# A change to a kernel

A Trainium2 kernel in raw Bass. Each change is traced through the code before it is run; then its result is given, and at the end why.

## The inputs

From the reference program:

~~~python
D_MODEL = 1024
BATCH = 1
SEQ = 512
DEPTH = 2
DEC_BATCH = 8
DEC_SEQ = 8
PAST_LEN = 4096
PAGE_SIZE = 128
N_MIXERS = 2
N_LAYERS_A = (DEPTH + 1) // 2
N_LAYERS_B = DEPTH // 2
PLE_DIM = 256
CONV_W = 4
D_RNN = 1536
N_BLOCKS_A = 6
BLOCK_A = D_RNN // N_BLOCKS_A
LRU_C = 8.0
INNER_M = 2 * D_MODEL
N_HEADS_M = 4
HEAD_DIM_M = INNER_M // N_HEADS_M
QKV_BLOCK = 4
N_QKV_BLOCKS = INNER_M // QKV_BLOCK
CHUNK_M = 64
D_FF = ((8 * D_MODEL + 3 * 256 - 1) // (3 * 256)) * 256
EPS = 1e-6
kernel_name = "hybrid_rglru_mlstm_decoder_step"
~~~

The reference program's inputs, by name, type and shape:

~~~text
x_prompt: float32 [1, 512, 1024]
x_sample: float32 [8, 8, 1024]
state_rglru_conv: float32 [1, 8, 3, 1536]
state_rglru_h: float32 [1, 8, 1536]
state_mlstm_conv: float32 [1, 8, 3, 2048]
state_mlstm_C: float32 [1, 8, 4, 512, 512]
state_mlstm_n: float32 [1, 8, 4, 512]
state_mlstm_m: float32 [1, 8, 4]
p_prompt: float32 [2, 1, 512, 256]
p_sample: float32 [2, 8, 8, 256]
norm_mix: float32 [2, 1024]
norm_ffn: float32 [2, 1024]
norm_final: float32 [1024]
rg_w_in: float32 [1, 1024, 3072]
rg_conv_w: float32 [1, 4, 1536]
rg_conv_b: float32 [1, 1536]
rg_w_r: float32 [1, 6, 256, 256]
rg_b_r: float32 [1, 1536]
rg_w_i: float32 [1, 6, 256, 256]
rg_b_i: float32 [1, 1536]
rg_lambda: float32 [1, 1536]
rg_w_out: float32 [1, 1536, 1024]
ml_w_in: float32 [1, 1024, 4096]
ml_conv_w: float32 [1, 4, 2048]
ml_conv_b: float32 [1, 2048]
ml_w_q: float32 [1, 512, 4, 4]
ml_w_k: float32 [1, 512, 4, 4]
ml_w_v: float32 [1, 512, 4, 4]
ml_w_gates: float32 [1, 6144, 8]
ml_b_gates: float32 [1, 8]
ml_norm: float32 [1, 2048]
ml_w_out: float32 [1, 2048, 1024]
ffn_w_up: float32 [2, 1024, 5632]
ffn_w_down: float32 [2, 2816, 1024]
ple_w_proj: float32 [2, 256, 1024]
ple_w_gate: float32 [2, 1024, 1024]
ple_b_gate: float32 [2, 1024]
~~~

## The kernel

This version passes the check below. Parts that the changes do not touch are left out, as marked.

~~~python
import itertools
from contextlib import ExitStack, contextmanager
import concourse.bass as bass
from concourse import mybir
F32 = mybir.dt.float32
F32R = mybir.dt.float32r
ALU = mybir.AluOpType
ACT = mybir.ActivationFunctionType
ds = bass.ds
P = 128
D_MODEL, SEQ, DEC_B, DEC_S = 1024, 512, 8, 8
N_STOK = DEC_B * DEC_S
GROUP_T = N_STOK // 2
T = SEQ + N_STOK
HALF_T = T // 2
HALF_TP = SEQ - HALF_T
D_RNN, INNER, D_FF, PLE = 1536, 2048, 2816, 256
CONV_W, TAIL = 4, 3
HEADS, HD = 4, 512
CX, CR, CI, CF = D_MODEL // P, D_RNN // P, INNER // P, D_FF // P
GROUPS = [(0, 8), (8, 8), (16, 6)]
EPS = 1e-6
SEG = TAIL + DEC_S
XB0 = TAIL + SEQ
WPAD = XB0 + DEC_B * SEG
WCONV = WPAD - TAIL
HSEG = 1 + DEC_S
WSCAN = SEQ + DEC_B * HSEG
NEG = -1.0e30
TOTAL = 484
RING = 4
FIRST = 1
UNITS = 8
CSLOTS = 6
HALVES = 2 * UNITS * HEADS
FORMS = {"11": (0, 0, 0), "12": (0, 1, 0), "22": (0, 1, 1), "s3": (0, 0, 1), "s1": (1, 0, 0), "s2": (1, 1, 0), "s4": (1, 2, 0)}
PRODUCTS = [("11", "x11"), ("12", "x21"), ("s2", "t2"), ("s3", "t3"), ("s1", "t1"), ("s4", "x22"), ("22", "t4")]
T_FORMS = ("t1", "t2", "t3", "t4")
UP_JOBS = [(g, j) for g, (_, gn) in enumerate(GROUPS) for j in range(gn // 2)]
FFN_SLABS = sum(8 * (gn // 2) + 4 * (gn // 2) for _, gn in GROUPS)
FFN_FIRST = (84, 84 + FFN_SLABS + 20 + 96)
GROUP_FIRST = [sum(12 * (gn // 2) for _, gn in GROUPS[:g]) for g in range(len(GROUPS))]
def seven(g, j):
    return g > 0 or j > 1
SEVEN_JOBS = [gj for gj in UP_JOBS if seven(*gj)]
def seven_first(layer, g, j):
    return FFN_FIRST[layer] + GROUP_FIRST[g] + 8 * j
SUM_SLABS = {seven_first(layer, g, j) + k + 1 for layer in range(2) for g, j in SEVEN_JOBS for k in range(4)}
LAYER_SUM_SLABS = 4 * len(SEVEN_JOBS)
SEVEN_STARTS = [(2, 0, 1, 3, 6, 4, 5, 7), (7, 0, 1, 6, 5, 2, 3, 4), (0, 4, 5, 6, 7, 1, 2, 3)]
FIRST_ORDER = [(0, 1, 2, 3, 4, 5, 6), (0, 1, 2, 3, 4, 5, 6), (0, 3, 4, 5, 1, 2, 6)]
DOWN_BANKS = [((0, 1, 6, 7), (2, 3, 4, 5)), ((0, 1, 6, 7), (2, 3, 4, 5))]
def seven_number(layer, g, j):
    return layer * len(SEVEN_JOBS) + SEVEN_JOBS.index((g, j))
def seven_banks(g, j):
    a, b, c, d, e, f, k, x = SEVEN_STARTS[g]
    for _ in range(j - (2 if g == 0 else 0)):
        a, b, c, d, e, f, k, x = d, f, k, e, x, b, c, a
    return (a, b, c, d, e, f, k), (tuple(sorted((x, a))), (b, c))
HI_SLOTS, LO_SLOTS, RAW_SLOTS = (0, 1), (2, 3), (4, 5)
STATES_STORED = [16 * (1 + len(range(slot, HALVES, CSLOTS))) for slot in range(CSLOTS)]
UNIT_BANKS = (4, 5, 6, 7)
VECS_LOADED = 16 * 7
ROWS_LOADED = 16 * 8
STATE_JOBS = 2
RG_N = 6
RG_SLABS = 10 * RG_N
DVE_SLABS = 4 * (RG_N - 1)
OUT_SLABS = (11, 1, 6, 6)
OUT_AHEAD = (5, 1, 6, 6)
def rg_slabs(s):
    return 0 if s == 0 else 10 * s - 2
def xb_use(s):
    return 2 * s if s else 1
def g_use(s):
    return 2 * s + 1
def r_use(b):
    return 2 * b + 2
# ... lines 79 to 86 stand in the diff
        return [("v0", (4,)), ("v1", (5,)), ("v2", (6,)), ("v3", (7,)), ("v4", (0,)), ("qt", UNIT_BANKS), ("gates", (2, 3)),
                ("qs", (1,)), ("gate_rows", (2, 3)), ("kt", UNIT_BANKS), ("ks", (0,)), ("vs", (4, 5)), ("sc0", (2,)), ("st", (6, 7)), ("sc13", (3,)),
                ("cols", (0,)), ("sel0", (1,)), ("sel2", (0,)), ("sc2s", (1,)), ("u0", UNIT_BANKS),
                ("r0", (2,)), ("r1", (3,)), ("r2", (1,)), ("r3", (2,)), ("pv0", (3,)), ("u1", UNIT_BANKS), ("pv1", (1,))] \
            + [(name, {"ds": (2,), "pv2": (3,), "pv3": (1,), "den": (3,), "cp0": (1,), "hp": (3,), "cp1": (2,), "cp2": (2,), "cn": (1,),
# ... lines 92 to 98 stand in the diff
DONE = {(h, name): i + 1 for i, (h, name, _) in enumerate(PIECES)}
DIAG_USED = [max(DONE[h, name] for name in ("v4", "qt", "qs", "kt", "ks", "vs")) for h in range(HEADS)]
def at(h, name):
    return BANKS[h, name][0]
FREED = {(h, name, b): sum(b in banks for _, _, banks in PIECES[:i + 1])
         for i, (h, name, own) in enumerate(PIECES) for b in own}
PROBS_AT = [0, 512, 896, 1152, 1280]
TOKEN_TILES = [(i * P, min(P, T - i * P)) for i in range(-(-T // P))]
class Tally:
    looped = None
    def __init__(self, step=1):
        self.step, self.at, self.k, self.j, self.per = step, 0, 0, None, 0
    def adv(self, n=1):
        if self.j is None:
            assert Tally.looped is None, "a tally that the loop doesn't know"
            self.at += n
        else:
            self.k += n
        return self.now()
    def now(self):
        if self.j is None or not self.per:
            return (self.at + self.k) * self.step
        return self.j * (self.per * self.step) + (self.at + self.k) * self.step
def is_zero(count):
    return isinstance(count, int) and count == 0
@contextmanager
def loop(eng, n, per):
    with eng.Fori(0, n) as j:
        Tally.looped = per
        for t, p in per.items():
            t.j, t.per, t.k = j, p, 0
        yield j
        for t, p in per.items():
            assert t.k == p, (t.k, p)
            t.j, t.k, t.at = None, 0, t.at + p * n
        Tally.looped = None
def hybrid_trunk(nc, I, O):
    ctx = ExitStack()
    with ctx:
        def sb_in(stack, name, shape, dt=F32):
            return stack.enter_context(nc.sbuf_tensor(name, shape, dt))
        def sb(name, shape, dt=F32):
            return sb_in(ctx, name, shape, dt)
        credits = {}
        def sem(name, credit=0):
            s = ctx.enter_context(nc.semaphore(name))
            credits[id(s)] = credit
            return s
        waits_passed = {}
        def give_credit(eng, *sems):
            for s in sems:
                eng.nop().then_inc(s, credits[id(s)])
        def stand_alone(eng):
            if Tally.looped is not None:
                eng.sem_inc(waits_passed[id(eng)])
        X = sb("X", [P, CX, T])
        RSTD = sb("RSTD", [P, T])
        SQUARE_SUM = sb("SQUARE_SUM", [P, 2, T])
        SQUARES = sb("SQUARES", [P, 2, T])
        IDENT = sb("IDENT", [P, P])
        ONES = sb("ONES", [P, P])
        VECS1 = sb("VECS1", [P, P])
        VECS2 = sb("VECS2", [P, P])
        LAM8 = sb("LAM8", [P, 3, CR])
        EPS_COL = sb("EPS_COL", [P, 1])
        RSTD_COLS = sb("RSTD_COLS", [P, 8])
        RG_STATE_IN = sb("RG_STATE_IN", [P, CR + 2, 32])
        RG_STATE_OUT = sb("RG_STATE_OUT", [P, CR, 36])
        ML_CONV_IN = sb("ML_CONV_IN", [P, CI, 24])
        ML_CONV_OUT = sb("ML_CONV_OUT", [P, CI, 27])
# ... lines 169 to 227 left out
        with ExitStack() as p0:
# ... lines 229 to 232 left out
            XC_HI, XC_LO = sb_in(p0, "XC_HI", [P, 2, T], F32R), sb_in(p0, "XC_LO", [P, 2, T], F32R)
# ... lines 234 to 314 left out
        ps = ctx.enter_context(nc.psum_tensor("ps", [P, 8, 512], F32))
# ... lines 316 to 327 left out
        act_step, dve_step, pool_step = sem("act_step"), sem("dve_step"), sem("pool_step")
# ... lines 329 to 356 left out
        piece_done = sem("piece_done")
# ... lines 358 to 400 left out
        def _(sp):
# ... lines 402 to 496 left out
            def ple(layer):
                for m in range(4):
                    slab(w_slab(I["ple_w_proj"][layer], 0, slice(m * 256, m * 256 + 256)))
                with loop(sp, 2, {lo_t: 8}) as j:
                    for m in range(2):
                        for k in range(4):
                            slab(w_slab(I["ple_w_gate"][layer], k, ds(j * 512 + m * 256, 256)))
# ... lines 504 to 518 left out
            with loop(sp, 4, {lo_t: 8}) as j:
                for m in range(2):
                    for k in range(4):
                        slab(w_slab(ml_in, k, ds(j * 512 + m * 256, 256)))
# ... lines 523 to 544 left out
            def spread_rows(h):
                for name in ("den", "ds"):
                    bank = at(h - 1, name)
                    sp.wait_ge(bank_freed[bank], FREED[h - 1, name, bank])
                sp.wait_ge(piece_done, DONE[h - 1, "ds"])
# ... lines 550 to 579 left out
            for g in range(2):
# ... lines 581 to 583 left out
                with loop(sp, 2, {lo_t: 8}) as j:
                    for m in range(2):
                        for k in range(4):
                            slab(w_slab(ml_out, 4 * g + k, ds(j * 512 + m * 256, 256)))
# ... lines 588 to 617 left out
        def _(pool):
# ... lines 619 to 662 left out
            def rg_pads(c0):
                pool.tensor_copy(
                    XB_PAD[:, :, XB0:XB0 + DEC_B * SEG].rearrange("p m (b t) -> p m b t", b=DEC_B)[:, :, :, 0:TAIL],
                    RG_STATE_IN[:, ds(c0, 2), 0:24].rearrange("p m (b t) -> p m b t", b=DEC_B)).then_inc(pads_ready, 1)
# ... lines 667 to 717 left out
            def g_lo(j, dst_h, dst_l, src):
                pool.tensor_tensor(dst_l[:, ds(j * 2, 2), :], src[:, :, :], dst_h[:, ds(j * 2, 2), :].bitcast(F32),
# ... lines 720 to 837 left out
            def values_lo(h):
                pool.wait_ge(v_high, h + 1)
                if not h:
                    pool.wait_ge(piece_done, DONE[h, "pv3"])
# ... lines 842 to 863 left out
            def small_lo(j, dst_h, dst_l):
                pool.wait_ge(y_hi, ys.adv())
                pool.tensor_tensor(dst_l[:, ds(j, 2), :], GATED[:, :, :], dst_h[:, ds(j, 2), :].bitcast(F32),
# ... lines 867 to 887 left out
        def _(act):
# ... lines 889 to 917 left out
            def prep(c0, gain, hi, norm=True):
                act.wait_ge(x_ready, xr.adv())
                stand_alone(act)
                for m in range(2):
                    if gain is None:
                        ins = act.activation(hi[:, ds(c0 + m, 1), :], X[:, ds(c0 + m, 1), :], ACT.Copy)
                    else:
                        ins = act.activation(hi[:, ds(c0 + m, 1), :], X[:, ds(c0 + m, 1), :], ACT.Copy,
                                             scale=VECS1[:, ds(gain + c0 + m, 1)])
                ins.then_inc(xn_hi, 1)
                if norm:
# ... lines 929 to 932 left out
                    act.activation(SQUARES[:, :, :], X[:, ds(c0, 2), :], ACT.Square).then_inc(sq_ready, 1)
# ... lines 934 to 1143 left out
            def gate(s, c, bias):
                return act.activation(GATE[:, c].rearrange("p (h n) -> p h n", h=2), psv[:, s, c, :, 0:HALF_T], ACT.Sigmoid,
                                      bias=VECS2[:, ds(bias, 1)])
# ... lines 1147 to 1299 left out
            def sample_values(h, g):
                act.wait_ge(piece_done, DONE[h, f"n{g}"])
                act.activation(NUM_ROWS[:, g, :], ps[:, 0, :], ACT.Copy).then_inc(bank_freed[0], 1)
            def squares(h):
                act.wait_ge(bank_freed[at(h, "pv3")], FREED[h, "pv3", at(h, "pv3")])
# ... lines 1305 to 1315 left out
            def square_denominators(h):
                for name in ("den", "ds"):
# ... lines 1318 to 1320 left out
            def prompt_normaliser(h):
                bank = at(h, "cn")
                act.wait_ge(piece_done, DONE[h, "cn"])
# ... lines 1324 to 1332 left out
                act.wait_ge(bank_freed[bank], FREED[h, "nt", bank])
                act.activation(N_Q[:, :, :], XC[:, 4 * h:4 * h + 4, SEQ:T], ACT.Square).then_inc(squares_s, 1)
            def gains(m):
                for c in range(2 * m, 2 * m + 2):
                    ins = act.activation(A_HI[:, c, :], X[:, c, :], ACT.Copy, scale=VECS1[:, G_MIX + 8 + c:G_MIX + 9 + c])
                ins.then_inc(xn_hi, 1)
            query(0, 0)
            query(0, 1)
            act.wait_ge(piece_done, DONE[0, "gates"])
            for hf in range(2):
                act.activation(SUMS[:, hf * HALF_T:hf * HALF_T + HALF_T], ps[:, 2 + hf, 0:HALF_T], ACT.Copy).then_inc(bank_freed[2 + hf], 1)
            link(act.activation(ABS_F[:, 0:P], IDENT[0:HEADS, :], ACT.Exp))
            act.wait_ge(f_ready, 1)
            link(act.activation(ABS_F[:, :], F_ROW[:, :], ACT.Abs))
            link(act.activation(ABS_F[:, :], ABS_F[:, :], ACT.Exp, scale=-1.0))
            act.activation(ABS_F[:, :], ABS_F[:, :], ACT.Ln, bias=1.0).then_inc(ln_ready, 1)
            sample_columns(0, "ks", K_T)
            sample_columns(0, "qs", Q_T)
            bank = at(0, "ks")
            act.wait_ge(bank_freed[bank], FREED[0, "ks", bank])
            for g in range(2):
                t0 = SEQ + g * GROUP_T
                for c in range(4):
                    ins = act.activation(
                        K_TOKENS[:, g, c, :].rearrange("p (j r t) -> p j r t", j=4, r=4),
                        K_T[:, c, t0:t0 + GROUP_T].rearrange("p (j t) -> p j t", j=4).unsqueeze(2).broadcast_to([P, 4, 4, DEC_S]), ACT.Copy)
            ins.then_inc(k_stack_in, 1)
            values_hi(0)
            act.activation(ONES_R[:, :], ONES[:, :], ACT.Copy).then_inc(ones_ready, 1)
            act.wait_ge(t1_ready, 1)
            act.activation(EXP_ROW[:, :], M_ROW[:, :], ACT.Exp, scale=-1.0)
            act.activation(OLD_W_ROW[:, :], OLD_W_ROW[:, :], ACT.Exp)
            link(act.activation(KEY_W_ROW[:, :], KEY_W_ROW[:, :], ACT.Exp))
            for g in range(2):
                ins = act.activation(
                    KEY_W_STACK[:, g, :].rearrange("p (j r t) -> p j r t", j=4, r=4)[:, :, 0:3, :],
                    KEY_W_ROW[:, SEQ + g * GROUP_T:SEQ + g * GROUP_T + GROUP_T].rearrange("p (j t) -> p j t", j=4)
                    .unsqueeze(2).broadcast_to([HEADS, 4, 3, DEC_S]), ACT.Copy)
            ins.then_inc(rows_ready, 1)
            key_stack(0)
            for h in range(HEADS):
                if h == 0:
                    bank = at(0, "sel2")
                    act.wait_ge(piece_done, DONE[0, "sel2"])
                    act.activation(SAMPLE_ROWS[:, :, :], ps[:, bank, 0:3 * N_STOK].rearrange("p (k t) -> p k t", k=3), ACT.Copy)\
                        .then_inc(bank_freed[bank], 1)
                    value_stack(0)
                    exps_(0)
                else:
                    for c in range(4):
                        query(h, c)
                    value(h, 0)
                    value(h, 1)
                    value_stack(h)
                    value(h, 2)
                    key_stack(h)
                    value(h, 3)
                    value(h, 4)
                    values_hi(h)
                    root_mean(h - 1, "hn", SEQ, N_STOK)
                    if h == HEADS - 1:
                        gains(0)
                        gains(1)
                    probs_hi(h)
                weighted_keys(h)
                if h == HEADS - 1:
                    gains(2)
                if h == 0:
                    act.wait_ge(rows_stored, 48)
# ... lines 1402 to 1408 stand in the diff
                square_denominators(h)
                prompt_state(h, 0)
                prompt_state(h, 1)
                root_mean(h, "hp", 0, SEQ)
                prompt_normaliser(h)
                if h + 1 < HEADS:
                    sample_columns(h + 1, "qs", Q_T)
                    sample_columns(h + 1, "ks", K_T)
                prompt_state(h, 2)
                sample_values(h, 1)
                if h == HEADS - 1:
                    for slot in HI_SLOTS:
                        act.wait_ge(c_stored[slot], STATES_STORED[slot])
                    for k in range(4):
                        split_hi()
                sample_end(h)
            for g in range(2):
                if g:
                    misc.adv(STATE_JOBS)
                    uses[0].adv()
                    uses[1].adv()
                with loop(act, 2, {**split_per(8), jobs: 8, uses[0]: 1, uses[1]: 1, blk: 2}) as j:
                    for m in range(2):
                        for k in range(4):
                            split_hi()
                        jobs.adv(4)
                        b = blk.adv()
                        act.wait_ge(psum_freed[m], uses[m].adv())
                        stand_alone(act)
                        act.activation(GATE[:, :, :], GATE[:, :, :], ACT.Sigmoid).then_inc(silu_done, 1)
                        act.wait_ge(y_ready, b)
                        stand_alone(act)
                        act.activation(B_HI[:, ds(4 * j + 2 * m, 2), :], GATED[:, :, :], ACT.Copy).then_inc(y_hi, 1)
                if g:
                    act.wait_ge(acc_clear, 4)
                else:
                    root_mean(HEADS - 1, "hn", SEQ, N_STOK)
                with loop(act, 2, {**split_per(8), jobs: 8, uses[0]: 1, uses[1]: 1,
                                   **({xr: 2, sq_t: 2} if g else {})}) as j:
                    for m in range(2):
                        for k in range(4):
                            split_hi()
                        jobs.adv(4)
                        uses[m].adv()
                        if g:
                            prep(4 * j + 2 * m, G_FFN + 8, A_HI)
            ffn(1, G_FFN + 8, A_HI, G_HI)
            last_ple(P_PROJ)
        @block.vector
        def _(dve):
            step, misc, jobs, hi_t, blk = Tally(), Tally(), Tally(), Tally(), Tally()
            uses = [Tally(), Tally()]
            ys = Tally()
            def link(ins):
                ins.then_inc(dve_step, 1)
                dve.wait_ge(dve_step, step.adv())
            def xn_lo(c0, gain, hi, lo):
                dve.wait_ge(xn_hi, hi_t.adv())
                if gain is None:
                    dve.tensor_tensor(lo[:, ds(c0, 2), :], X[:, ds(c0, 2), :], hi[:, ds(c0, 2), :].bitcast(F32),
                                      ALU.subtract).then_inc(xn_ready, 1)
                    return
                for m in range(2):
                    ins = dve.scalar_tensor_tensor(
                        lo[:, ds(c0 + m, 1), :], X[:, ds(c0 + m, 1), :], VECS1[:, ds(gain + c0 + m, 1)],
                        hi[:, ds(c0 + m, 1), :].bitcast(F32), ALU.mult, ALU.subtract)
                ins.then_inc(xn_ready, 1)
            def evac_padded(dst, s):
                R = RSTD[:, :]
# ... lines 1478 to 1486 left out
            def conv(src, dst, c0, V, cw, cb, per):
                for k in range(CONV_W):
                    for m in range(2):
                        o = dst[:, m, 0:WCONV]
                        wk = V[:, ds(cw + k * per + c0 + m, 1)]
                        if k == 0:
                            ins = dve.tensor_scalar(o, src[:, m, 0:WCONV], wk, V[:, ds(cb + c0 + m, 1)], ALU.mult, ALU.add)
# ... lines 1494 to 1567 left out
            def rg_xc_lo(s):
                dve.wait_ge(xc_hi, s + 1 + FIRST)
                xp, xs = xc_seg(s)
                hp, hs = tight(XC_HI)
                lp, ls = tight(XC_LO)
                dve.tensor_tensor(lp, xp, hp.bitcast(F32), ALU.subtract)
# ... lines 1574 to 1675 left out
            def add_to_x(n_slabs, s, c0, ready):
                dve.wait_ge(slab_used, jobs.adv(n_slabs) + 2 * RING)
                xx = pair4(X[:, ds(c0, 2), :])
# ... lines 1679 to 1743 left out
            def ahead(layer, g, j, part):
                if part == 0:
# ... lines 1746 to 1817 left out
            def ple(P_PROJ, gain, hi, lo):
# ... lines 1819 to 1822 left out
                with loop(dve, 2, {jobs: 8, uses[0]: 1, uses[1]: 1, hi_t: 2, step: 2, sq_sum: 2}) as j:
                    for m in range(2):
# ... lines 1825 to 1828 left out
                        link(dve.tensor_tensor(GATE[:, :, :], GATE[:, :, :], P_PROJ[:, ds(c0, 2), :], ALU.mult))
                        dve.tensor_tensor(X[:, ds(c0, 2), :], X[:, ds(c0, 2), :], GATE[:, :, :], ALU.add).then_inc(x_ready, 1)
# ... lines 1831 to 2031 left out
            def sample_denominators(h):
                bank = at(h, "ds")
                dve.wait_ge(piece_done, DONE[h, "ds"])
# ... lines 2035 to 2039 left out
                dve.wait_ge(bank_freed[bank], FREED[h, "ds", bank])
            def prompt_denominators(h):
                bank = at(h, "den")
                if h == 0:
                    dve.wait_ge(rows_spread, 16)
                dve.wait_ge(piece_done, DONE[h, "den"])
                link(dve.scalar_tensor_tensor(DEN[:, 0:SEQ], ps[:, bank, :], -1.0, EXP_NEG_M[:, 0:SEQ], ALU.mult, ALU.max))
                dve.tensor_tensor(DEN[:, 0:SEQ], ps[:, bank, :], DEN[:, 0:SEQ], ALU.max).then_inc(bank_freed[bank], 1)
                dve.wait_ge(bank_freed[bank], FREED[h, "den", bank])
# ... lines 2049 to 2056 left out
            for h in range(HEADS):
# ... lines 2058 to 2089 left out
                square_mean(h, "hp", 0, 0, SEQ)
# ... lines 2091 to 2116 left out
            for g in range(2):
                if g:
                    states()
                with loop(dve, 2, {jobs: 8, uses[0]: 1, uses[1]: 1, blk: 2, ys: 2}) as j:
                    for m in range(2):
# ... lines 2122 to 2129 left out
                        dve.tensor_tensor(GATED[:, :, :], GATE[:, :, :], XC[:, ds(8 * g + 4 * j + 2 * m, 2), :], ALU.mult)\
# ... lines 2131 to 2145 left out
        def _(pe):
# ... lines 2147 to 2153 left out
            def job(s, pairs, operand, before=None, first=0, last=None, own=False, hi_first=False):
                if first == 0:
                    use(s)
                for i in range(first, pairs if last is None else last):
# ... lines 2158 to 2160 left out
                    if hi_first and i == 0:
                        n = slabs.adv()
                        pe.wait_ge(hi_ready, n + DVE_SLABS + LAYER_SUM_SLABS)
                        for part in range(2):
                            if part:
                                pe.wait_ge(lo_ready, n + RING)
                            for k, m, h in itertools.product(range(2), range(2), range(2)):
# ... lines 2168 to 2170 left out
                                if part:
# ... lines 2172 to 2226 left out
            def between(i):
                pe.wait_ge(xn_ready, i + 1)
                if i == 2:
                    pe.wait_ge(rows_loaded, ROWS_LOADED)
                    use(1)
                    pe.transpose(ps[:, 4, P:P + 112], VEC_ROWS[0:112, 1, :], IDENT[0:112, 0:112])
                    pe.transpose(ps[:, 4, 256:384], N_IN_ROWS[:, :], IDENT[:, :])
                    for c in range(CR):
                        pe.transpose(ps[:, 5, c * 32:c * 32 + 32], RG_IN_ROWS[:, c * P:c * P + P], IDENT[0:32, 0:32])
                    for c in range(CI):
                        ins = pe.transpose(ps[:, 6, c * 24:c * 24 + 24], ML_IN_ROWS[:, c * P:c * P + P], IDENT[0:24, 0:24])
                    ins.then_inc(misc_done, 1)
                if i == 3:
                    use(1)
                    pe.wait_ge(diag_ready, 1)
                    for t0, n in TOKEN_TILES:
                        dst = ps[:, 4, t0:t0 + n] if t0 < SEQ else ps[:, 5, 0:n]
                        ins = pe.matmul(dst, ONES[0:n, :], DIAG[0:n, t0:t0 + n], start=True, stop=True)
                    ins.then_inc(misc_done, 1)
            job(0, 4, chunks(A_HI, A_LO), between)
# ... lines 2247 to 2383 left out
            def last_ple(P_HI, P_LO, hi, lo, xn0):
# ... lines 2385 to 2387 left out
                def between(i):
                    if i == 1:
                        use(1)
                        pe.wait_ge(xf_ready, 2)
                        for t in range(4):
                            for c in range(4):
                                ins = turn_out(t, c, 4 + t, c * P)
                        ins.then_inc(turned, 1)
                    if i == 2:
                        pe.wait_ge(xf_ready, 3)
                        pe.wait_ge(tile_sums, 1)
                        for c in range(4):
                            turn_out(4, c, 4, c * P)
                        for t in range(5):
                            if t % 2 == 0:
                                pe.wait_ge(tile_sums, 2 + t // 2)
                            for c in range(2):
                                ins = turn_out(t, 4 + c, 5 + t // 2, t % 2 * 2 * P + c * P)
                        ins.then_inc(turned, 1)
                job(0, 4, chunks(hi, lo), between)
# ... lines 2408 to 2454 left out
            def projection(h, name):
# ... lines 2456 to 2458 left out
                for c in range(4):
                    for j in range(4):
                        rows = slice(32 * j, 32 * j + 32)
                        ins = pe.matmul(ps[32 * c:32 * c + 32, UNIT_BANKS[j], :], QKV_DIAG[rows, "qk".index(name), c, rows], XC[rows, 4 * h + c, 0:SEQ],
# ... lines 2463 to 2492 left out
                        ins = pe.transpose(ps[:, bank, c * P:c * P + P], K_TOKENS[:, g, c, :], IDENT[:, :])
                done(h, "st", ins)
            def key_rows(h, i):
                bank = at(h, f"r{i}")
                take(h, f"r{i}")
                for j in range(4):
                    ins = pe.transpose(ps[:, bank, :].rearrange("p (c j x) -> p j c x", c=4, j=4)[:, j], K_T[:, j, i * P:i * P + P], IDENT[:, :])
                done(h, f"r{i}", ins)
            def scores(h, i, bank, c0):
                for c in range(4):
                    ins = pe.matmul(ps[:, bank, c0:c0 + SEQ - i * P], K_T[:, c, i * P:i * P + P], Q_T[:, c, i * P:SEQ], start=c == 0, stop=c == 3)
                return ins
            def first_scores(h):
                for name in ("qt", "kt"):
                    for bank in BANKS[h, name]:
                        pe.wait_ge(bank_freed[bank], FREED[h, name, bank])
                take(h, "sc0")
                done(h, "sc0", scores(h, 0, at(h, "sc0"), 0))
            def scores_13(h):
                take(h, "sc13")
                scores(h, 1, at(h, "sc13"), 0)
                done(h, "sc13", scores(h, 3, at(h, "sc13"), 384))
            def scores_2s(h):
                take(h, "sc2s")
                bank = at(h, "sc2s")
                scores(h, 2, bank, 0)
                for name in ("qs", "ks"):
                    pe.wait_ge(bank_freed[at(h, name)], FREED[h, name, at(h, name)])
                for c in range(4):
                    ins = pe.matmul(ps[0:N_STOK, bank, 2 * P:2 * P + N_STOK], K_T[:, c, SEQ:T], Q_T[:, c, SEQ:T], start=c == 0, stop=c == 3)
                done(h, "sc2s", ins)
            def unit(h, u):
                g, kc = divmod(u, 4)
                n = 2 * UNITS * h + 2 * u
                if u == 0:
                    pe.wait_ge(q_old_ready, h + 1)
                if kc == 0:
                    take(h, f"n{g}")
                for half in range(2):
                    pe.wait_ge(c_loaded[(n + half) % CSLOTS], 16 * ((n + half) // CSLOTS + 1))
                for j in range(4):
                    ins = pe.matmul(ps[32 * j:32 * j + 32, 0, :], Q_OLD[:, kc, 4 * g + j, :], C_HALVES[:, (n + j // 2) % CSLOTS, j % 2, :],
                                    start=kc == 0, stop=kc == 3)
                if kc == 3:
                    done(h, f"n{g}", ins)
                if u == 0:
                    for name in ("st", "vs"):
                        for bank in BANKS[h, name]:
                            pe.wait_ge(bank_freed[bank], FREED[h, name, bank])
                take(h, f"u{u}")
                for j in range(4):
                    ins = pe.matmul(ps[:, 4 + j, :], KW_STACK[32 * j:32 * j + 32, g, kc * P:kc * P + P], V_STACK[32 * j:32 * j + 32, g, :],
                                    start=True, stop=True)
                done(h, f"u{u}", ins)
            def weighted(h, v, between=None):
                bank = at(h, f"pv{v}")
                if v == 0:
                    for name in ("sc0", "sc13", "sc2s"):
                        pe.wait_ge(bank_freed[at(h, name)], FREED[h, name, at(h, name)])
                take(h, f"pv{v}")
                if h:
                    if v == 0:
                        pe.wait_ge(probs_high, 4 * h)
                        pe.wait_ge(v_low, 4 * h + 4)
                    cols = slice(v * P, v * P + P)
                    for part in range(3):
                        if v == 0 and part == 2:
                            pe.wait_ge(probs_low, 4 * h)
                        for i in range(4):
                            own = slice(PROBS_AT[i], PROBS_AT[i + 1])
                            a, b = ((v_hi(h, i)[:, cols], P_HI_OF[h][:, own]), (V_LO[:, i, cols], P_HI_OF[h][:, own]),
                                    (v_hi(h, i)[:, cols], PROBS_LO[:, own]))[part]
                            ins = pe.matmul(ps[:, bank, i * P:SEQ], a, b, start=i == 0 and part == 0, stop=i == 3 and part == 2)
                        if between:
                            between(part)
                    done(h, f"pv{v}", ins)
                    return
                for i in range(4):
                    ins = pe.matmul(ps[:, bank, i * P:SEQ], V_ROWS[:, i, v * P:v * P + P], PROBS[:, PROBS_AT[i]:PROBS_AT[i + 1]],
                                    start=i == 0, stop=i == 3)
                    if between and i < 3:
                        between(i)
                done(h, f"pv{v}", ins)
            def denominators(h):
                bank = at(h, "den")
                take(h, "den")
                if h:
                    pe.wait_ge(ones_ready, 1)
                    for part, t in enumerate((P_HI_OF[h], PROBS_LO)):
                        for i in range(4):
                            ins = pe.matmul(ps[:, bank, i * P:SEQ], ONES_R[:, :], t[:, PROBS_AT[i]:PROBS_AT[i + 1]],
                                            start=i == 0 and part == 0, stop=i == 3 and part == 1)
                    done(h, "den", ins)
                    return
                for i in range(4):
                    ins = pe.matmul(ps[:, bank, i * P:SEQ], ONES[:, :], PROBS[:, PROBS_AT[i]:PROBS_AT[i + 1]], start=i == 0, stop=i == 3)
                done(h, "den", ins)
            def sample_sums(h, part):
                bank = at(h, "ds")
                if part == 0:
                    take(h, "ds")
                    pe.wait_ge(nq_ready, h + 1)
                    pe.matmul(ps[:, bank, 0:N_STOK], ONES[0:N_STOK, :], own_probs[h % 2], start=True, stop=False)
                    for c in range(4):
                        pe.matmul(ps[:, bank, 0:N_STOK], ONES[:, :], N_Q[:, c, :], start=False, stop=c == 3)
                else:
                    for kb in range(2 * part - 2, 2 * part):
                        for g in range(2):
                            c0 = N_STOK + 8 * kb + 4 * g
                            ins = pe.matmul(ps[:, bank, c0:c0 + 4], KW_STACK[:, g, kb * P:kb * P + P].bitcast(F32), KEY_SEL[:, g, :],
                                            start=True, stop=True)
                    if part == 2:
                        done(h, "ds", ins)
            def state_passes(h, kc, i, bank, parts):
                keys = slice(kc * P, kc * P + P)
                for part in parts:
                    k, v = ((K_HI[:, i, keys], v_hi(h, i)), (K_LO[:, i, keys], v_hi(h, i)),
                            (K_HI[:, i, keys], V_LO[:, i, :]))[part]
                    if part == 2 and kc == 0:
                        pe.wait_ge(v_low, 4 * h + i + 1)
                    ins = pe.matmul(ps[:, bank, :], k, v, start=i == 0 and part == 0, stop=i == 3 and part == 2)
                return ins
            def prompt_state(h, kc, between=None):
                bank = at(h, f"cp{kc}")
                if h or kc:
                    take(h, f"cp{kc}")
                if h and kc == 0:
                    states_of_high_values(h)
                for i in range(4):
                    ins = state_passes(h, kc, i, bank, (0, 1, 2) if kc else (2,))
                    if between and i < 3:
                        between(i)
                done(h, f"cp{kc}", ins)
            def states_of_high_values(h):
                bank = at(h, "cp0")
                pe.wait_ge(v_high, h + 1)
                pe.wait_ge(k_high, 4 * h + 4)
                for part in range(2):
                    if part:
                        pe.wait_ge(k_low, h + 1)
                    for i in range(4):
                        state_passes(h, 0, i, bank, (part,))
            def prompt_sums(h):
                bank = at(h, "cn")
                take(h, "cn")
                pe.wait_ge(k_sums, h + 1)
                for kc in range(4):
                    ins = pe.matmul(ps[:, bank, kc:kc + 1], SUMS[:, kc * P:kc * P + P], ONES[:, 0:1], start=True, stop=True)
                done(h, "cn", ins)
# ... lines 2642 to 2652 left out
                    c0 = v * N_STOK
                    pe.matmul(ps[:, nbank, c0:c0 + N_STOK], V_ROWS[0:N_STOK, 4, v * P:v * P + P], own_probs[h % 2], start=True, stop=False, skip_group_check=True)
                    for g in range(2):
                        ins = pe.matmul(ps[:, nbank, c0 + g * GROUP_T:c0 + g * GROUP_T + GROUP_T], NUM_ROWS[:, g, v * P:v * P + P], own,
                                        start=False, stop=g == 1, skip_group_check=True)
                done(h, "nt", ins)
            def square_sum(h, name, c0, n, src, ready):
                bank = at(h, name)
                take(h, name)
                pe.wait_ge(ready, h + 1)
                done(h, name, pe.matmul(ps[:, bank, c0:c0 + n], ONES[:, :], src, start=True, stop=True))
            def prompt_squares(h):
                square_sum(h, "hp", 0, SEQ, Q_T[:, 0, 0:SEQ], sums_p)
            pe.wait_ge(et_ready, 1)
            pe.wait_ge(psum_freed[0], uses[0].now())
            gates(XM, CI, (0, 4, 8), xm_copied)
            pe.wait_ge(psum_freed[1], uses[1].now())
            for i in range(5):
                value(0, i)
            gates(XM, CI, (12,), xm_copied)
            gates(XC, 0, (0, 4, 8), xc_silu)
            projection(0, "q")
            done(0, "gates", gates(XC, 0, (12,), xc_silu))
            sample_projection(0, "q")
            take(0, "gate_rows")
            pe.wait_ge(gate_sel, 1)
            for hf in range(2):
                ins = pe.matmul(ps[0:36, 2 + hf, 0:HALF_T], GATE_SEL[:, :], SUMS[:, hf * HALF_T:hf * HALF_T + HALF_T], start=True, stop=True)
            done(0, "gate_rows", ins)
            projection(0, "k")
            sample_projection(0, "k")
            value_stack(0)
            first_scores(0)
            sample_key_rows(0)
            scores_13(0)
            take(0, "cols")
            pe.wait_ge(rows_ready, 1)
            for i, (t0, n) in enumerate(TOKEN_TILES):
                for k, t in enumerate((A_ROW, KEY_W_ROW)):
                    pe.transpose(ps[0:n, 0, i * 8 + 4 * k:i * 8 + 4 * k + 4], t[:, t0:t0 + n], IDENT[0:4, 0:4])
            for g in range(2):
                ins = pe.transpose(ps[:, 0, 40 + 4 * g:44 + 4 * g], KEY_W_STACK[:, g, :], IDENT[0:4, 0:4])
            done(0, "cols", ins)
            broadcast("sel0", MAX_ROW)
            sample_broadcasts()
            scores_2s(0)
            for h in range(HEADS):
                if h == 0:
                    unit(0, 0)
                    for i in range(4):
                        key_rows(0, i)
                    weighted(0, 0)
                    unit(0, 1)
                    weighted(0, 1)
                else:
                    projection(h, "q")
                    value(h, 0)
                    value(h, 1)
                    value_stack(h)
                    projection(h, "k")
                    value(h, 2)
                    square_sum(h - 1, "hn", 0, N_STOK, N_Q[:, 0, :], sums_s)
                    sample_key_rows(h)
                    value(h, 3)
                    value(h, 4)
                    first_scores(h)
                    unit(h, 0)
                    scores_13(h)
                    scores_2s(h)
                    unit(h, 1)
# ... lines 2723 to 2732 stand in the diff
                if h:
                    prompt_state(h, 0)
                    unit(h, 5)
                else:
                    take(h, "cp0")
                    states_of_high_values(h)
                    unit(h, 5)
                    prompt_state(h, 0)
                prompt_state(h, 1)
                prompt_squares(h)
                unit(h, 6)
                def small_products(i):
                    if i == 0:
                        prompt_sums(h)
                    elif h + 1 < HEADS:
                        sample_projection(h + 1, "qk"[i - 1])
                prompt_state(h, 2, small_products)
                unit(h, 7)
                state_and_numerators(h)
            def states():
                use(0)
                pe.wait_ge(bank_freed[at(HEADS - 1, "ds")], FREED[HEADS - 1, "ds", at(HEADS - 1, "ds")])
                pe.wait_ge(bank_freed[at(HEADS - 1, "cn")], FREED[HEADS - 1, "cn", at(HEADS - 1, "cn")])
                for c in range(CR):
                    pe.transpose(ps[0:36, c // 4, (c % 4) * P:(c % 4) * P + P], RG_STATE_OUT[:, c, :], IDENT[:, :])
                pe.transpose(ps[:, 3, 0:P], N_SAMPLES[:, :, :, :].rearrange("p b h k -> p (b h k)"), IDENT[:, :])
                pe.transpose(ps[0:16, 3, P:2 * P], N_PROMPT[:, :, :].rearrange("p h k -> p (h k)"), IDENT[:, :]).then_inc(misc_done, 1)
                use(1)
                for c in range(CI):
                    ins = pe.transpose(ps[0:27, 4 + c // 4, (c % 4) * P:(c % 4) * P + P], ML_CONV_OUT[:, c, :], IDENT[:, :])
                ins.then_inc(misc_done, 1)
            y0 = y_done[0]
            for g in range(2):
                if g:
                    states()
                if g == 0:
                    for b in range(4):
                        pe.wait_ge(bank_freed[b], max(n for (_, _, at), n in FREED.items() if at == b))
                    job(0, 4, chunks(A_HI, A_LO), lambda i: pe.wait_ge(xn_ready, 16 + i + 1), hi_first=True)
                    square_sum(HEADS - 1, "hn", HALF_T, N_STOK, N_Q[:, 0, :], sums_s)
                    pe.wait_ge(bank_freed[7], FREED[HEADS - 1, "u7", 7])
                    job(1, 4, chunks(A_HI, A_LO))
                    for s in range(2):
                        job(s, 4, chunks(A_HI, A_LO))
                else:
                    with loop(pe, 2, {slabs: 8, uses[0]: 1, uses[1]: 1}) as j:
                        for s in range(2):
                            job(s, 4, chunks(A_HI, A_LO))
                with loop(pe, 2, {slabs: 8, uses[0]: 1, uses[1]: 1}) as j:
                    for s in range(2):
                        job(s, 4, chunks(B_HI, B_LO), lambda i: pe.wait_ge(y_lo, y0 + 4 * g + i + 1 + FIRST))
            y_done[0] += 8
            ffn(1, A_HI, A_LO, G_HI, G_LO, 12, 20)
            last_ple(P_HI, P_LO, A_HI, A_LO, 24)
_OUTS = [("y_prompt", (1, 512, 1024)), ("y_sample", (8, 8, 1024)),
         ("rg_conv_p", (1, 1, 3, 1536)), ("rg_h_p", (1, 1, 1536)), ("ml_conv_p", (1, 1, 3, 2048)),
         ("ml_C_p", (1, 1, 4, 512, 512)), ("ml_n_p", (1, 1, 4, 512)), ("ml_m_p", (1, 1, 4)),
         ("rg_conv_s", (1, 8, 3, 1536)), ("rg_h_s", (1, 8, 1536)), ("ml_conv_s", (1, 8, 3, 2048)),
         ("ml_C_s", (1, 8, 4, 512, 512)), ("ml_n_s", (1, 8, 4, 512)), ("ml_m_s", (1, 8, 4))]
def kernel(**inputs):
    import numpy as _np
    import concourse.bacc as _bacc
    from concourse import mybir as _mybir
    from concourse.bass_utils import run_bass_kernel_spmd as _run
    nc = _bacc.Bacc("TRN2", target_bir_lowering=False, num_devices=1, dynamic_dma_scratch_size=1024)
    arrays, ins, outs = {}, {}, {}
    for name in inputs:
        a = _np.ascontiguousarray(inputs[name])
        arrays[f"in_{name}_dram"] = a
        ins[name] = nc.dram_tensor(f"in_{name}_dram", a.shape, _mybir.dt.from_np(a.dtype), kind="ExternalInput").ap()
# ... lines 2803 to 2807 left out
~~~

## The check

Each version is built for the chip and then run in the instruction-level simulator with its race detector on. The run must end, and the outputs must be finite and agree with the reference within bounds. A version can fail by a data race, a semaphore race, a deadlock, NaN or inf, wrong values, a read of memory that it has not written, or a refusal by the build. The simulator fills memory that was never written with NaN and refuses most reads of bytes that still belong to an earlier tile. The race detector takes semaphore waits and drains, with what follows from them, as order. Queue order serves between TensorE's matmuls and transposes, except in the row-tile case below; on another engine it does not order a compute instruction's write after an earlier compute instruction's read, whatever the distance. It also counts as data races, when nothing orders them, two engines on one PSUM bank and 32-partition quadrant, reads included; two matmuls from different row tiles of one tiling mode into one bank and quadrant; and two Pool instructions in which different Q7 cores both read or both write the same 16 partitions, the cores being counted from each operand's start partition. A wait on an engine's compute instruction covers its earlier compute instructions. Most reads of SBUF or PSUM bytes last written under another tensor's name are refused, padding included.

## Change 1, to the kernel above

~~~diff
--- before.py
+++ after.py
@@ -79,8 +79,10 @@
 def i_use(b):
     return 2 * b + 3 if b < RG_N - 1 else 2 * RG_N
 def head_order(h):
-    tail = [("u2", UNIT_BANKS), ("ds", (1,)), ("pv2", (2,)), ("n0", (0,)), ("u3", UNIT_BANKS), ("pv3", (3,)), ("den", (2,)),
-            ("u4", UNIT_BANKS)] + [("cp0", (3,)), ("u5", UNIT_BANKS)][::1 if h else -1] + [("cp1", (1,)), ("hp", (2,)), ("u6", UNIT_BANKS), ("cn", (3,))] \
+    middle = [("u2", UNIT_BANKS), ("ds", (1,)), ("pv2", (2,)), ("n0", (0,)), ("u3", UNIT_BANKS), ("pv3", (3,)), ("den", (2,))]
+    if h:
+        middle = [("u2", UNIT_BANKS), ("pv1", (3,)), ("n0", (0,)), ("u3", UNIT_BANKS), ("ds", (1,)), ("pv2", (2,)), ("pv3", (3,)), ("den", (2,))]
+    tail = middle + [("u4", UNIT_BANKS)] + [("cp0", (3,)), ("u5", UNIT_BANKS)][::1 if h else -1] + [("cp1", (1,)), ("hp", (2,)), ("u6", UNIT_BANKS), ("cn", (3,))] \
         + [("next qs", (2,)), ("next ks", (3,))] * (h + 1 < HEADS) \
         + [("cp2", (1,)), ("n1", (0,)), ("u7", UNIT_BANKS), ("cp3", (1,)), ("nt", (2,))]
     if h == 0:
@@ -92,7 +94,7 @@
                        "next qs": (3,), "next ks": (1,)}.get(name, banks)) for name, banks in tail]
     return [("qt", UNIT_BANKS), ("v0", (3,)), ("v1", (2,)), ("vs", (0, 1)), ("kt", UNIT_BANKS), ("v2", (2,)),
             ("hn", (3,)), ("st", (4, 5)), ("v3", (2,)), ("v4", (6,)), ("sc0", (1,)), ("u0", UNIT_BANKS), ("sc13", (2,)), ("sc2s", (3,)),
-            ("u1", UNIT_BANKS), ("r0", (1,)), ("r1", (2,)), ("r2", (3,)), ("r3", (1,)), ("pv0", (2,)), ("pv1", (3,))] + tail
+            ("u1", UNIT_BANKS), ("r0", (1,)), ("r1", (2,)), ("r2", (3,)), ("r3", (1,)), ("pv0", (2,))] + tail
 PIECES = [(h + {"hn": -1, "next qs": 1, "next ks": 1}.get(name, 0), name.split()[-1], banks)
           for h in range(HEADS) for name, banks in head_order(h)] + [(HEADS - 1, "hn", (4,))]
 BANKS = {(h, name): banks for h, name, banks in PIECES}
@@ -1402,7 +1404,10 @@
                 for v in range(4):
                     prompt_values(h, v)
                     key_hi(h, v)
-                sample_values(h, 0)
+                    if h and v == 1:
+                        sample_values(h, 0)
+                if not h:
+                    sample_values(h, 0)
                 squares(h)
                 if h == HEADS - 1:
                     gains(3)
@@ -2723,10 +2728,13 @@
                     for i in range(4):
                         key_rows(h, i)
                     weighted(h, 0)
+                unit(h, 2)
+                if h:
                     weighted(h, 1)
-                unit(h, 2)
+                    unit(h, 3)
                 weighted(h, 2, lambda i: sample_sums(h, i))
-                unit(h, 3)
+                if not h:
+                    unit(h, 3)
                 weighted(h, 3)
                 denominators(h)
                 unit(h, 4)
~~~

### Trace

1. The diff, hunk by hunk.
- Hunk 1, `head_order`: for h ≥ 1 the order becomes u2, pv1 (bank 3), n0 (bank 0), u3 (banks 4–7), ds (1), pv2 (2), pv3 (3), den (2). Head 0 keeps its order.
- Hunk 2: `("pv1", (3,))` leaves the fixed list of h ≥ 1. `DONE` and `FREED` follow `PIECES`.
- Hunk 3, ScalarE: for h ≥ 1, `sample_values(h, 0)` moves inside the `v` loop, after `key_hi(h, 1)`. It touches `ps[:, 0, :]`, `NUM_ROWS[:, 0, :]` and `bank_freed[0]`.
- Hunk 4, TensorE: for h ≥ 1 the order becomes `weighted 0, unit 2, weighted 1, unit 3, weighted 2, weighted 3`.

2. Does TensorE's `done` order match the new `PIECES`? `DONE` is the list index plus 1, so the increments of `piece_done` must come in list order.
- `unit(h, 2)`: `divmod(2, 4)` gives kc = 2, so only `done u2`.
- `weighted(h, 1)`: `done pv1`.
- `unit(h, 3)`: kc = 3, so `done n0`, then `done u3`.
- `weighted(h, 2, ...)`: `between(part)` runs for parts 0, 1 and 2; part 2 gives `done ds`, then `done pv2` follows.
- Then pv3 and den.

This sequence, u2, pv1, n0, u3, ds, pv2, pv3, den, equals `middle`. For h = 0 the code gives u2, ds, pv2, n0, u3, pv3, which is the old list. The counts agree.

3. Does any bank's own sequence change? For h ≥ 1:
- Bank 0: vs, n0, n1.
- Bank 1: r0, r3, ds, cp1.
- Bank 2: r1, pv0, pv2, den.
- Bank 3: r2, pv1, pv3, cp0.
- Banks 4–7: u1, u2, u3, u4.

Each is the old sequence, so every `FREED` value, a count per bank, is unchanged. `pv1` is in bank 3 in both versions. Only `DONE` values shift: u2 from +2 to +1, pv1 from +1 to +2, n0 from +5 to +3, u3 from +6 to +4, ds from +3 to +5, pv2 from +4 to +6, counted from pv0. `take` and `done` are left out.

4. Can the state loads starve `unit(h, 3)`? With h = 1, `n = 16 + 2u`.
- u2 uses halves 20 and 21, slots 2 and 3, and waits `c_loaded` ≥ 64.
- u3 uses halves 22 and 23, slots 4 and 5, and also waits for 64.
- Slots 4 and 5 last held halves 16 and 17, which belong to u0.
- For h = 3, u3 uses halves 54 and 55, slots 0 and 1, count 160. Those slots last held halves 48 and 49, again u0.

For its slots, the load of u3 therefore needs only the store of u0, well behind. The SP lines that place the loads are left out. The printed `spread_rows(h)` waits on pieces of head h − 1, all earlier than anything moved in head h.

5. Does ScalarE's new order form a cycle with TensorE? ScalarE runs `prompt_values 0, key_hi 0, prompt_values 1, key_hi 1, sample_values 0, prompt_values 2`.
- `sample_values` waits `DONE[h, "n0"]`. To reach it TensorE needs u2 taken, pv1 done, `take n0` long past at kc = 0, and the `c_loaded` waits of step 4.
- `take pv1` needs bank 3 freed by r2's reader. In the old order pv1 also preceded `key_hi(h, 2)` on ScalarE whenever `prompt_values(h, 1)` waits on pv1, so r2's release cannot hang on a later `key_hi`. The bodies of `prompt_values` and `key_hi` are left out.
- n0 now comes before pv2 on TensorE, and `sample_values 0` comes before `prompt_values 2` on ScalarE. The two orders agree.
- `take pv2` needs pv0 freed, which `prompt_values 0` or VectorE handles ahead of the moved call.

No printed line closes a loop on this engine.

6. VectorE is not touched by the diff, yet two pairs swap on TensorE: (pv1, u2) and (ds and pv2, u3). A cycle needs TensorE to block on a VectorE release that stands behind a VectorE wait for a later piece.
- Pair one: u2 now precedes pv1. `take u2` needs u1 freed. A cycle arises if the consumer of u1 stands behind a wait on pv1. Four `key_rows` and pv0 lie between u1 and pv1 in the old order, and head 0 likewise has u1 before pv1.
- After pv1, `take u3` needs u2 freed. If VectorE handles pv1 and then u2, both are done on TensorE by then.
- `take u3` comes before ds. If VectorE ran `sample_denominators(h)`, with `dve.wait_ge(piece_done, DONE[h, "ds"])`, before the drain of u2, TensorE would stall at `take u3` for ever. The old list had u2 before ds, and a consumer following that list drains u2 first.
- `take ds` needs r3 freed and `nq_ready` ≥ h + 1. If either stood behind the drain of u3, the old order would have hung, since ds preceded u3. If VectorE handles ds and then u3, u3 merely waits in its banks until `take u4`.

The VectorE head loop, lines 2058 to 2089, is left out, so its order cannot be confirmed; the printed lines give no cycle.

7. Is the earlier write of `NUM_ROWS[:, 0, :]` ordered after its last read? The last readers are the transposes of piece st of head h on TensorE, since `NUM_ROWS` is a view of `K_TOKENS`. ScalarE waits `DONE[h, "n0"]`, a later TensorE instruction, and a wait on an engine's compute instruction covers its earlier compute instructions. The Trainium skill, PSUM — Partial Sum Buffer, states that matmuls start and complete in program order. The same page warns that an increment on a trailing nop is not a completion signal; `done` receives `ins`, the matmul itself. The next reader is nt of head h, after `take n1` and `sample_values(h, 1)`, which is unchanged.

8. PSUM conflicts. The moved read of bank 0 follows `done n0` and increments `bank_freed[0]`, which `take(h, "n1")` at u = 4 awaits. While the n0 group is open in bank 0, pv1 writes bank 3, so no `start=True` clears its bits. The u3 row-tile matmuls write banks 4 + j, one bank each, behind `take u3`.

9. Did a shifted `DONE` value carry an implied order that is now lost? Before, `DONE u2` implied pv1, and `DONE n0` or `DONE u3` implied ds and pv2.
- Operands of pv1 and pv2 are `v_hi`, `V_LO`, `P_HI_OF[h]` and `PROBS_LO`. pv3 reads these later and den reads the last two, so their overwriters must wait beyond those reads.
- ds reads `N_Q`. ScalarE rewrites `N_Q` after `FREED[h, "nt", bank]`, far later.
- `squares(h)` waits `FREED[h, "pv3"]`, and pv3 still follows ds and pv2.
- `KW_STACK` is read by ds and by u4 to u7, which come later still.
- ScalarE formerly reached `squares` after n0; it still does.

Conversely, `DONE ds` now implies more than before. No printed writer leans on a lost order.

10. Semaphores and space. `bank_freed[0]` gets the same increments, with n0's between vs's and n1's, each gated by `piece_done`. No wait is removed, no tensor is added, and no operand changes engine. The accumulation order within each group is the same, so values are the same.

11. Weighing. The piece list, TensorE and ScalarE agree, and per-bank counts are unchanged. The riskiest new access is the earlier ScalarE copy into `NUM_ROWS[:, 0, :]`, closed by `act.wait_ge(piece_done, DONE[h, f"n{g}"])`. The open risk is a deadlock at `take u3` through the unprinted VectorE or SP order, which the printed lines do not show. The forecast is a pass.

Verdict before the run: it passes the check (chance of passing: 82 in 100).

### Result

The version failed with a data race.

~~~text
PsumBankConflict: PSUM bank conflict (core 0): DVE READ(ps) and the earlier PE WRITE(ps) both use PSUM bank 1, partitions 0-31, and nothing orders them: the earlier instruction is PE instruction #6968 and engine DVE is only synchronized with PE instructions through #6964.
Prior Instruction I-15878 :  PE Matmult out=[dt.float32@ps_set+604:[[4096, 128], [1, 4]]] in=[dt.float32@RG_STATE_IN_set+196:[[448, 128], [1, 4]], dt.float32@KW_STACK_set+896:[[1024, 128], [1, 128]]] start_tensor_calc=True stop_tensor_calc=True tile_size=(128, 128) tile_position=(0, 0)  update:S[piece_done]++1
Current Instruction I-7491 : DVE TensorScalarPtr wait:S[piece_done]>=73 out=[dt.float32@SQUARE_SUM_set+1088:[[1152, 128], [1, 64]]] in=[dt.float32@ps_set+512:[[4096, 128], [1, 64]], -1, dt.float32@RG_STATE_IN_set+64:[[448, 128], [1, 64]]] op0=AluOpType.mult reverse0=False op1=AluOpType.max reverse1=False apply_transpose=False is_tensor_scalar_addr=False is_scalar_tensor_tensor=True is_tensor_tensor_scan=False negate_second_output=False  update:S[dve_step]++1
~~~

## Trying a fix

VectorE's read of `ps_set+512`, bank 1, waits for 73, which is `DONE[1, "ds"]`: head 0 has 48 pieces and ds is the 25th of head 1. The write at `ps_set+604` is the last ds matmul (512 + 64 + 24 + 4), PE #6968. In `weighted` for h ≥ 1, `between(2)` issues four ds matmuls, #6965 to #6968, after the final pv2 matmul #6964. `done` for pv2 is called later but attaches to that older `ins`, so pv2's increment makes 73 and ds makes 74. Likely a left-out VectorE wait on the old, later u3 covered this; the change put u3 before ds. The repair must issue a pv2 matmul after ds, as head 0's `i < 3` form and `prompt_state` do. Swapping list entries would contradict the order of the `done` calls.

~~~diff
--- before.py
+++ after.py
@@ -2569,6 +2569,6 @@
                                     (v_hi(h, i)[:, cols], PROBS_LO[:, own]))[part]
                             ins = pe.matmul(ps[:, bank, i * P:SEQ], a, b, start=i == 0 and part == 0, stop=i == 3 and part == 2)
-                        if between:
-                            between(part)
+                            if between and i == 2:
+                                between(part)
                     done(h, f"pv{v}", ins)
                     return
~~~

Each part now calls `between` before its fourth matmul, so ds completes and increments to 73 before the last pv2 matmul makes 74. The ds matmuls use bank 1 and pv2 uses bank 2, so neither clears the other's bits; the sums keep their order. The ds waits come one matmul earlier, which adds no new dependency. The remaining risk is another access that leaned on the old u3 count in left-out VectorE lines; a pass is more likely. Chance of passing: 82 in 100.

The patched version passed the check.

The run confirms that one pv2 matmul behind ds puts the two increments in list order; the patched version was not run on a chip. It cures the fault and keeps the change's order of pieces. Nothing is given up beyond the fourth matmul of each part of pv2 now following that part's ds matmuls. The try said that the repair must issue a pv2 matmul after ds, which is too strict: marking pv2 before the ds calls of part 2, with the two list entries swapped to match, would also give each count to its own piece (not run). The first try's earlier VectorE wait on u3 was a guess at left-out lines. No other printed place needs mending: `prompt_state` already has `i < 3`.

## Why change 1 failed

`piece_done` is a count, and `DONE` is the list index plus 1, so a wait for a piece's `DONE` value by itself covers that piece only where its own increment comes no later in the count than its place in `PIECES`. The original kernel swaps ds and pv2 too; an earlier wait on n0 or u3, both then later than ds, likely covered it.

The Trainium skill, PSUM — Partial Sum Buffer, says two engines overlapping on one bank and quadrant raise a collision error and corrupt reads, even at disjoint columns. A chip could thus return wrong data (not run).

The trace in hindsight. Step 2 went wrong: "part 2 gives `done ds`, then `done pv2` follows". It took the order of the Python calls for the order of the increments.

Step 7 noted that `done` receives the matmul itself but did not apply this to step 2.

Step 9 saw the lost order, "`DONE n0` or `DONE u3` implied ds and pv2", but did not check the reader in `sample_denominators`. Its line "`DONE ds` now implies more than before" missed that this count does not cover ds itself. Step 8 checked banks 0, 3 and 4 to 7 but not bank 1, where VectorE reads while TensorE still writes ds. Step 11 repeated the error of step 2: "The piece list, TensorE and ScalarE agree" is false for h ≥ 1. The deadlock feared in steps 6 and 11 is absent from the patched version, which keeps that order of pieces.

To carry over. When pieces counted on one semaphore are reordered, list the increments by the issue position of the instruction that carries each one, not by the order of the marking calls. For every piece moved earlier, check the readers as well as the writers that its wait used to cover.
